# A change to a kernel

A Trainium2 kernel in raw Bass. Each change is traced through the code before it is run; then its result is given, and at the end why.

## The inputs

From the reference program:

~~~python
D_MODEL = 1024
BATCH = 1
SEQ = 512
DEPTH = 2
GRID_W = 64
CTX_LEN = 256
HEAD_DIM = 64
D_CONV = 512
CONV_K = 31
NA_HEADS = 8
NA_MAX_ROWS = 8
NA_COLS = 16
WA_HEADS = 8
WA_KV_HEADS = 2
WA_WINDOW = 128
WA_BLOCK = 128
ROPE_BASE = 10000.0
EPS = 1e-6
D_NA = NA_HEADS * HEAD_DIM
D_WA = WA_HEADS * HEAD_DIM
D_WA_KV = WA_KV_HEADS * HEAD_DIM
SPLIT_SIZES = (2 * D_CONV, D_CONV, D_NA, D_NA, D_NA, D_NA, D_WA, D_WA_KV, D_WA_KV, D_WA, 3 * D_MODEL)
D_IN = sum(SPLIT_SIZES)
SPLIT_POINTS = tuple(int(v) for v in np.cumsum(SPLIT_SIZES)[:-1])
SPLIT_STARTS = (0,) + SPLIT_POINTS
N_MIXERS = 2
LRU_WIDTH = 1280
LRU_BLOCKS = 10
LRU_BLOCK_W = LRU_WIDTH // LRU_BLOCKS
LRU_CONV = 4
LRU_C = 8.0
N_HEADS = 16
N_KV = 4
GROUP = N_HEADS // N_KV
N_BRANCH = 3
CMP_BLOCK = 32
CMP_STRIDE = 16
CMP_HIDDEN = 256
SEL_BLOCK = 64
N_SELECT = 8
WINDOW = 512
Q_BLOCK = 64
FORCED_BONUS = 1e4
NEG = -1e30
Q_COLS = N_HEADS * HEAD_DIM
KV_COLS = 2 * N_KV * HEAD_DIM
D_FF = 3072
FFN_CONV = 3
def setup_inputs(seed=0):
    out = dict(first_inputs(seed))
    for name, value in second_inputs(seed + 1).items():
        if name != "x":
            out[name + "_2"] = value
    return out
def setup_inputs(seed=0):
    import zlib
    import numpy as np
    out = dict(_drawn_inputs(seed))
    spreads = {}
    factors = {'norm_g': 8.0,
     'b_ada': 3.615,
     'conv_b': 8.0,
     'cln_g': 8.0,
     'cln_b': 8.0,
     'na_q_norm': 8.0,
     'na_k_norm': 8.0,
     'na_rpb': 8.0,
     'wa_q_norm': 8.0,
     'wa_k_norm': 8.0,
     'wa_sink': 8.0,
     'lru_gate_b_2': 180.096,
     'nsa_cmp_b1_2': 64.0,
     'ffn_conv_b_2': 30.648,
     'lru_norm_g_2': 64.0,
     'lru_conv_b_2': 64.0,
     'lru_gate_w_2': 47.424,
     'lru_a_param_2': 62.04,
     'nsa_norm_g_2': 8.0,
     'nsa_w_in_2': 3.337,
     'nsa_cmp_pos_2': 8.0,
     'nsa_cmp_w1_2': 5.437,
     'nsa_cmp_w2_2': 4.496,
     'nsa_w_out_2': 3.132,
     'ffn_norm_g_2': 8.0,
     'lru_w_in_2': 8.0,
     'lru_conv_w_2': 8.0,
     'lru_w_out_2': 8.0}
    for name, (base, spread) in spreads.items():
        noise = np.random.default_rng([zlib.crc32(name.encode()), seed]).standard_normal(out[name].shape)
        drawn = base * np.exp(spread * noise) if base else spread * noise
        out[name] = jnp.asarray(drawn.astype(out[name].dtype))
    for name, factor in factors.items():
        out[name] = (out[name] * factor).astype(out[name].dtype)
    return out
~~~

## The kernel

This version passes the check below. Parts that the changes do not touch are left out, as marked.

~~~python
import itertools
import math
from contextlib import ExitStack
import numpy as np
import concourse.bass as bass
from concourse import mybir
F32 = mybir.dt.float32
F32R = mybir.dt.float32r
ALU = mybir.AluOpType
ACT = mybir.ActivationFunctionType
AX = mybir.AxisListType
S = 512
NCTX = 256
NT = S + NCTX
# ... lines 15 to 18 left out
NSPL = 3
# ... lines 20 to 34 left out
SM_N = _n
# ... lines 36 to 57 left out
    def did(self, name, *keys, by=1):
        n = self.count[name] = self.count.get(name, 0) + by
        self.latest[name.split("_")[0]] = (name, n)
        for k in keys:
            self.at.setdefault(k, []).append((name, n))
        return self.sem(name), by
# ... lines 64 to 66 left out
    def due(self, who, *keys):
        need, seen = {}, self.seen.setdefault(who, {})
        for k in listed(keys):
            for name, n in (self.known[k] if self.known is not None else ()):
                if n > seen.get(name, 0):
                    need[name] = seen[name] = n
        return [(self.sem(name), n) for name, n in sorted(need.items())]
# ... lines 74 to 77 left out
        self.slot, self.after = {}, {}
    def take(self, name):
        i = self.idle.pop(0)
        self.slot[name], self.after[name] = i, self.free[i]
# ... lines 82 to 98 left out
        self.banks, self.free, self.held, self.after = banks, free, {}, {}
    def take(self, name, which):
        self.held[name] = which
        self.after[name] = listed([self.free[i] for i in which])
# ... lines 103 to 110 left out
    def then_inc(self, sem, by): return self
    def wait_ge(self, sem, n): return self
    def matmul(self, *a, **k): return self
    def transpose(self, *a, **k): return self
    def activation(self, *a, **k): return self
    def preload_act_table_set(self, *a): return self
    def tensor_copy(self, *a, **k): return self
    def tensor_tensor(self, *a, **k): return self
# ... lines 119 to 124 left out
    def memset(self, *a, **k): return self
    def dma_start(self, *a, **k): return self
# ... lines 127 to 135 left out
NTK, RX = (NT, S), (R768, R512)
# ... lines 137 to 140 left out
def score_parts(L, br):
    return NA_CTX + (WA_WIN if br else NA_WIN) + (CTX_Q if L == 0 else [])
# ... lines 143 to 189 left out
LAST = ("f", 1)
BORDER = ("root", ("o", 0))
class Plan:
# ... lines 193 to 195 left out
        self.W, self.wj, self.parts = [], {}, {}
# ... lines 197 to 199 left out
        for L in range(2):
# ... lines 201 to 211 left out
        self.parts[name] = parts
# ... lines 213 to 452 left out
    def attn(self, L, br):
# ... lines 454 to 650 left out
        elif u[0] in ("vt", "gt"):
# ... lines 652 to 762 left out
    def nsa_scores(self):
        parts = [(g, qt, b, kt) for g in range(4) for qt in range(4) for b in range(2) for kt in range(qt + 1)]
# ... lines 765 to 789 left out
def build(nc, t, out):
# ... lines 791 to 793 left out
    with ctx:
# ... lines 795 to 798 left out
        CO = sb("CO", [128, 512])
# ... lines 800 to 817 left out
        OO, QA, QB, KA, KB, VV, QG, PT, AGH, AGL = ({} for _ in range(10))
        MKR, IDR, RC, ER, BS, BT = ([None, None] for _ in range(6))
        for L in range(2):
            with ExitStack() as lay:
                ntk = NTK[L]
# ... lines 823 to 829 left out
                n4 = 4 * ntk
                CC[L], = placed(0, ("C", [128, 4, ntk], F32))
                Y[L], = placed(4 * n4, ("Y", [128, 8, ntk], F32))
                CSG[L], = placed(n4, ("SG", [128, 4, ntk], F32))
                CGH[L], CGL[L] = placed(2 * n4, ("CGh", [128, 4, ntk], F32R), ("CGl", [128, 4, ntk], F32R))
                def operands(br):
                    return [(f"QA{br}", [128, 2, ntk], F32R), (f"QB{br}", [128, 2, ntk], F32R), (f"KA{br}", [128, 2, NT], F32R), (f"KB{br}", [128, 2, NT], F32R)]
                def shared(br):
                    return [(f"V{br}", [128, 6, 192], F32), (f"Pa{br}", [128, 512], F32), (f"Pb{br}", [128, 512], F32)]
                def set_of(br, a, b):
                    QA[L, br], QB[L, br], KA[L, br], KB[L, br] = a
                    VV[L, br], pa, pb = b
                    PT[L, br] = [pa, pb]
                OO[L, 0], = placed(n4, ("O0", [128, 4, ntk], F32))
                AGH[L, 0], AGL[L, 0] = placed(2 * n4, ("Gh0", [128, 4, ntk], F32R), ("Gl0", [128, 4, ntk], F32R))
                pad = NT + 45 if L == 0 else S + 30
                got = placed(2 * n4, *operands(0), *shared(0), ("QG0", [128, 1], F32), ("BS", [128, 4, 256], F32), ("BT", [128, 1024], F32), *[(f"AP{i}", [128, pad], F32) for i in range(4)])
                set_of(0, got[0:4], got[4:7])
# ... lines 848 to 855 stand in the diff
                    v, pa, pb = shared(1)
                    low = placed(n4, v, pa, *more[0:2])
                    high = placed(6 * n4, *operands(1), pb, more[2], *rest)
# ... lines 859 to 865 stand in the diff
        with ExitStack() as p2:
            RG = sb("RG", [128, 10, S], F32, p2)
            XS = [sb(f"XS{i}", [128, 2, S], F32R, p2) for i in range(3)]
        with ExitStack() as p2:
            Q2 = [sb(f"Q2{i}", [128, 4, S], F32R, p2) for i in range(2)]
            PTN = [sb(f"PTN{i}", [128, 512], F32, p2) for i in range(4)]
# ... lines 872 to 916 left out
        did, due, here = E.did, E.due, E.here
        P = Plan([PS[:, i, :] for i in range(4)], [STAT[:, i, :] for i in range(8)], T, U)
# ... lines 919 to 921 left out
        def sm(name, a=0, n=None):
            o, w = SM_AT[name]
            return smc(o + a, o + a + (w - a if n is None else n))
# ... lines 925 to 933 left out
        half = {j: i % NSPL for i, j in enumerate(rounded)}
        earlier = {j: ("wfree", rounded[i - NSPL]) if i >= NSPL else None for i, j in enumerate(rounded)}
        def sp_loads(sp, upto):
            while done["sync"] <= min(upto, len(P.W) - 1):
# ... lines 938 to 941 left out
                sp.dma_start(RAW[j % NRAW][:, 0:n], t[name][i, :, c0:c0 + n]).then_inc(*did(f"q_w{j % NRAW}", ("raw", j), by=16))
                done["sync"] += 1
        def act_split(act, upto):
            while done["act"] <= min(upto, len(P.W) - 1):
                j = done["act"]
                n, how = P.W[j][3:5]
                if how and how != POOLED:
                    for w in due("act", ("raw", j), earlier[j]):
                        act.wait_ge(*w)
                    act.activation(WH[half[j]][:, 0:n], RAW[j % NRAW][:, 0:n], ACT.Copy).then_inc(*did("act_whi", ("whi", j)))
                done["act"] += 1
        def dve_split(dve, upto):
            while done["dve"] <= min(upto, len(P.W) - 1):
                j = done["dve"]
                n, how = P.W[j][3:5]
                if how == 1:
                    for w in due("dve", ("whi", j)):
                        dve.wait_ge(*w)
                    dve.tensor_tensor(WL[half[j]][:, 0:n], RAW[j % NRAW][:, 0:n], WH[half[j]][:, 0:n].bitcast(F32), ALU.subtract).then_inc(*did("dve_wlo", ("wlo", j)))
                done["dve"] += 1
        def pool_split(pool, its):
            for j in its:
# ... lines 964 to 967 left out
                pool.tensor_tensor(WL[half[j]][:, 0:n], RAW[j % NRAW][:, 0:n], WH[half[j]][:, 0:n].bitcast(F32), ALU.subtract).then_inc(*did("pool_wlo", ("wlo", j), ("turn", done["turn"])))
        def pool_weights(pool, upto):
            while done["pool"] <= min(upto, len(P.W) - 1):
                j = done["pool"]
                n, how = P.W[j][3:5]
                if how == POOLED:
                    for w in due("pool", ("raw", j), earlier[j], ("turn", done["turn"])):
                        pool.wait_ge(*w)
                    pool.tensor_copy(WH[half[j]][:, 0:n], RAW[j % NRAW][:, 0:n]).then_inc(*did("pool_whi", ("whi", j)))
                    pool_split(pool, [j])
                done["pool"] += 1
        def ahead(name, part=0):
            return P.wj[name, part] + NSPL - 1
        def pe_linear(pe, name, rhs, ranges, need, among=None):
            ps = pairs.of(name)
            parts = P.parts[name]
            total, seen = sum(len(ks) for _, ks in parts), 0
            for part, (_, ks) in enumerate(parts):
# ... lines 986 to 1000 left out
                mm.then_inc(*did("pe_lin", ("wfree", j), ("lin", name) if part == len(parts) - 1 else ("linpart", name, part)))
# ... lines 1002 to 1009 left out
        def dve_square(dve, sq, k):
            last, b = buf(("sqt", sq, k - 1)), buf(("sqt", sq, k))
            for a0, n, c in RANGES[sq]:
                for w in due("dve", ("sqx", sq, k - 1), ("sqx", sq, k), ("sqa", sq, k - 1) if k > 1 else None):
                    dve.wait_ge(*w)
                dve.tensor_tensor(b[:, a0:a0 + n], b[:, a0:a0 + n], last[:, a0:a0 + n], ALU.add).then_inc(*did("dve_sq", ("sqa", sq, k)))
        def pe_square(pe, sq, k, parts=None):
# ... lines 1017 to 1023 left out
        def act_rsqrt(act, rs, n, load=True):
# ... lines 1025 to 1032 left out
            for i, h in enumerate(hs):
                for w in due("act", (rs, "ln", i)):
                    act.wait_ge(*w)
                act.activation(y[:, h], y[:, h], ACT.Exp, scale=-0.5).then_inc(*did("act_rs", (rs, "exp", i)))
# ... lines 1037 to 1082 left out
        def act_rms(act, sq, hh, bias_of, split=None):
            for k in range(8):
# ... lines 1085 to 1087 left out
                for q, (a0, n, c) in enumerate(R768 if sq == "in" else R512):
# ... lines 1089 to 1092 left out
                    else:
                        act.activation(hh[:, k, a0:a0 + n], h[:, a0:a0 + n], ACT.Identity, bias=bias_of(k, q)).then_inc(*did("act_h", ("hh", sq, k, q)))
# ... lines 1095 to 1104 left out
        def act_root1(act, q):
# ... lines 1106 to 1111 left out
            act.activation(y, y, ACT.Exp, scale=-0.5).then_inc(*did("act_rs", ("r1", q, 2)))
# ... lines 1113 to 1129 left out
        def act_context(act, k):
            for w in due("act", ("hxc", k)):
                act.wait_ge(*w)
            act.activation(HH[1][:, k, S:NT], context(k), ACT.Identity, bias=MODS[1][:, k, 1:2]).then_inc(*did("act_h", ("hhc", k)))
# ... lines 1134 to 1153 left out
        def sp_begin(sp):
            sp.dma_start(SMA[:, :], t["sm"][:, 0:SM_1]).then_inc(*did("q_sm", ("sm",), by=16))
            sp.dma_start(CO[:, :], t["co"][:, :]).then_inc(*did("q_co", ("co",), by=16))
            for i in range(32):
                for w in due("sync", ("mm0", i - NMOD) if i >= NMOD else None):
                    sp.wait_ge(*w)
                sp.dma_start(MW[i % NMOD][:, :], t["w_ada0"][i, :, :]).then_inc(*did(f"q_mw{i % NMOD}", ("mw", i), by=16))
                if i == 27:
                    sp_loads(sp, 1)
        def pool_begin(pool):
            pool.memset(EPSC[:, :], EPS).then_inc(*did("pool_set", ("eps",), ("turn", 0)))
# ... lines 1165 to 1203 left out
        def act_row0(act, c):
            for w in due("act", ("mm0", 8 * c + 7), ("turn0", c - 2) if c >= 2 else None):
                act.wait_ge(*w)
            act.activation(ROW[0:2, c % 2, :], rows0(c)[0:2, :], ACT.Copy).then_inc(*did("act_row", ("row0", c)))
# ... lines 1208 to 1220 left out
        def act_mod_end(act, c):
            ps = pairs.of(("mod", c))
            for g in range(1 if c == 3 else 3 if c >= 0 else 4):
# ... lines 1224 to 1228 left out
                act.activation(buf(name)[0:2, a0:a0 + n], ps[32 * g:32 * g + 2, 0:n], ACT.Copy).then_inc(*did("act_row", ("row", c)))
        def dve_mod_end(dve, c):
# ... lines 1231 to 1237 left out
            dve.tensor_tensor(dst, p3[:, :, 0:2], sm(f"b_ada{L}", m0, n).unsqueeze(2).broadcast_to([128, n, 2]), ALU.add).then_inc(*did("dve_mod", ("modv", c), *[x for x in (key, gate) if x]))
        def act_begin(act):
            for i in range(6):
                src = t["x"][128 * i:128 * i + 128, :] if i < 4 else t["ctx"][128 * (i - 4):128 * (i - 4) + 128, :]
                act.dma_start(XT[i][:, :], src).then_inc(*did(f"q_xt{i}", ("xt", i), by=16))
            for w in due("act", ("sm",)):
                act.wait_ge(*w)
            act.activation(CS[:, :], sm("cc"), ACT.Silu).then_inc(*did("act_cs", ("cs",)))
# ... lines 1246 to 1256 left out
            act.activation(NM[:, 16:22], NM[:, 16:22], ACT.Exp, scale=-0.5).then_inc(*did("act_rs", ("root0", 2)))
            act_row0(act, 1)
            act_rms(act, "in", HH[0], lambda k, q: MODS[0][:, k, q:q + 1], (2, 1))
        def dve_begin(dve):
            for w in due("dve", ("sm",)):
                dve.wait_ge(*w)
            dve.tensor_scalar(B1, sm("b_ada0", 8, 8), 1.0, None, ALU.add).then_inc(*did("dve_mod", ("b1",)))
# ... lines 1264 to 1288 left out
        def dve_turn0(dve, c):
# ... lines 1290 to 1292 left out
            dve.tensor_tensor(MODS[0][:, 2 * c:2 * c + 2, :], ps[:, 0:4].rearrange("p (k q) -> p k q", k=2), sm("b_ada0", 2 * c, 2).unsqueeze(2).broadcast_to([128, 2, 2]), ALU.add).then_inc(*did("dve_mod", ("sh0", c)))
            for f in range(2):
                k = 2 * c + f
                dve.tensor_scalar(AB[:, k, :], ps[:, 4 + 2 * f:6 + 2 * f], B1[:, k:k + 1], sm("norm_g0", k, 1), ALU.add, ALU.mult).then_inc(*did("dve_mod", ("ab0", c)))
# ... lines 1297 to 1301 left out
        def act_decay(act):
# ... lines 1303 to 1305 left out
            act.activation(C8[:, 1, :], C8[:, 0, :], ACT.Exp, scale=-1.0).then_inc(*did("act_c8", ("c8", 1)))
# ... lines 1307 to 1365 left out
        def pool_conv(pool, L):
# ... lines 1367 to 1369 left out
            for m in range(4):
                pool.memset(APD[L][m][:, :], 0.0).then_inc(*did("pool_set", ("apz", L)))
# ... lines 1372 to 1379 left out
        def act_conv(act, L):
            here("act", ("conv", L))
            for m in range(4):
# ... lines 1383 to 1389 left out
                act.activation(buf(("csg", L, m))[:, 0:NTK[L]], pairs.of(("cb", L, m))[:, 0:NTK[L]], ACT.Sigmoid).then_inc(*did("act_gate", ("csg", L, m)))
# ... lines 1391 to 1393 left out
        def dve_taps(dve, L):
            cw = SM_AT[f"conv_w{L}"][0]
            for group in (((0,), (1,), (2,), (3,)) if L == 0 else ((0, 1), (2, 3))):
                for k in range(31):
                    for m in group:
                        for a0, n, o in segs(L):
                            src, wt = APD[L][m][:, o - 15 + k:o - 15 + k + n], smc(cw + 31 * m + k, cw + 31 * m + k + 1)
                            dst = CC[L][:, m, a0:a0 + n]
                            if k == 0:
                                for w in due("dve", ("glu", L, m)):
                                    dve.wait_ge(*w)
                                dve.tensor_scalar(dst, src, wt, sm(f"conv_b{L}", m, 1), ALU.mult, ALU.add).then_inc(*did("dve_tap", ("tap", L, m, k, a0)))
# ... lines 1406 to 1434 left out
        def act_ln(act, L, u):
            ntk = NTK[L]
            for m in range(4) if u[0] in ("ln1", "ln3") else ():
                if u[0] == "ln1":
                    for w in due("act", ("cenm", L, m), was(("csq", L, m))):
                        act.wait_ge(*w)
                    act.activation(buf(("csq", L, m))[:, 0:ntk], CC[L][:, m, :], ACT.Square).then_inc(*did("act_csq", ("csq", L, m)))
                else:
                    for w in due("act", ("lny", L, m), ("sm",)):
                        act.wait_ge(*w)
                    act.activation(CC[L][:, m, :], CC[L][:, m, :], ACT.Silu, bias=sm(f"cln_b{L}", m, 1), scale=sm(f"cln_g{L}", m, 1)).then_inc(*did("act_ln", ("lns", L, m)))
# ... lines 1446 to 1452 left out
        def dve_ln(dve, L, u):
            ntk = NTK[L]
            sums = buf(("csq", L, 0))[:, 0:ntk]
            if u[0] == "ln0":
                for m in range(1, 4):
# ... lines 1458 to 1460 left out
                    dve.tensor_tensor(sums, first, CC[L][:, m, :], ALU.add).then_inc(*did("dve_cen", ("csum", L, m)))
            if u[0] == "ln1":
                for m in range(4):
                    for w in due("dve", ("mean", L)):
                        dve.wait_ge(*w)
                    dve.scalar_tensor_tensor(CC[L][:, m, :], pairs.of(("mean", L))[:, 0:ntk], -1.0 / 512, CC[L][:, m, :], ALU.mult, ALU.add).then_inc(*did("dve_cen", ("cenm", L, m), ("cen", L)))
                for m in range(1, 4):
                    for w in due("dve", ("csq", L, m), ("csa", L, m - 1) if m > 1 else ("csq", L, 0)):
                        dve.wait_ge(*w)
                    dve.tensor_tensor(sums, sums, buf(("csq", L, m))[:, 0:ntk], ALU.add).then_inc(*did("dve_cen", ("csa", L, m)))
            if u[0] == "ln3":
                for m in range(4):
                    for w in due("dve", (("ln", L), "done")):
                        dve.wait_ge(*w)
                    dve.tensor_tensor(CC[L][:, m, :], CC[L][:, m, :], buf((("ln", L), "y"))[:, 0:ntk], ALU.mult).then_inc(*did("dve_ln", ("lny", L, m)))
            if u[0] == "ln2":
                dve_rsqrt(dve, ("ln", L), pairs.of(("var", L)), ntk, 1.0 / 512, ("csm", L))
            if u[0] == "ln4":
# ... lines 1479 to 1484 left out
                dve.tensor_tensor(CGL[L][:, m, :], CSG[L][:, m, :], CGH[L][:, m, :].bitcast(F32), ALU.subtract).then_inc(*did("dve_g", ("cgl", L, m), *([("attn", L, 1)] if m == 3 else [])))
# ... lines 1486 to 1502 left out
        def slot(br, p, f):
            return p // 2 if br else f
        def out_bank(L, f):
            return PS[:, 2, 512 * f:512 * f + S] if L else PS[:, 2, 0:NT]
# ... lines 1507 to 1520 left out
        def pe_step(pe, L, u):
            nm, k, n = u[1], u[2], u[5]
            ps, j = pairs.of(nm), P.wj[nm, 0]
            hi, lo = WH[half[j]], WL[half[j]]
# ... lines 1525 to 1531 left out
            if k == 0 and nm in KEEP_OWN:
                for w in due("pe", pairs.after[nm], ("co",)):
                    pe.wait_ge(*w)
                spare["part"] = ps[:, 768:1024]
# ... lines 1536 to 1538 left out
            spare["part"] = ps[:, 768:1024] if k < n - 1 else spare.get("mod")
            for a, w_, c in ranges_of(L, nm[0]):
                for q, (wt, x) in enumerate(((hi, xh), (hi, xl), (lo, xh))):
# ... lines 1542 to 1544 left out
        def pe_attn(pe, L, br):
            here("pe", ("attn", L, br))
            B = P.banks[L, br]
            for u in P.orders[L, br]:
# ... lines 1549 to 1553 left out
                elif u[0] == "vt":
                    pe_values(pe, u[1])
                elif u[0] == "max":
                    pe_max(pe, L, br, u, B)
                elif u[0] == "tr":
                    pe_rows(pe, L, br, u, B)
                elif u[0] == "st":
# ... lines 1561 to 1568 stand in the diff
                    pe_tick(pe, *u[1:])
                elif u[0] == "modend":
                    pe_mod_end(pe, u[2])
                elif u == ("split", ("ag", L, br, 0)):
                    here("pe", ("attnout", L, br))
        def pe_norm(pe, L, br, u):
            nm = u[1]
# ... lines 1576 to 1593 left out
        def pe_max(pe, L, br, u, B):
            p, f, j = u[3:]
            tiles, s, ps = maxima(L, br)[j], slot(br, p, f), B.of(u)
            q, keys = [QA[L, br][:, f, 128 * t_:128 * t_ + 128] for t_ in range(NTK[L] // 128)], KA[L, br][:, s, :]
# ... lines 1598 to 1616 left out
        def pe_rows(pe, L, br, u, B):
            p, f, half = u[3:]
            tiles = range(4, 6) if half else range(4)
            for w in due("pe", ("mxs", L, br, p, f, half) if br else [("mx", L, br, p, f, j) for j in ((4,) if half else range(4))], B.after[u]):
                pe.wait_ge(*w)
            for i, t_ in enumerate(tiles):
                mm = pe.transpose(B.of(u)[0:1, 128 * i:128 * i + 128], NM[:, 32 * f + t_:32 * f + t_ + 1], ident)
            mm.then_inc(*did("pe_row", ("rowt",) + u[1:]))
        def pe_scores(pe, L, br, u, B):
            p, f, k = u[3:]
            s, ps = slot(br, p, f), B.of(u)
            parts = score_parts(L, br)[k]
            for w in due("pe", [("row", L, br, p, f, h) for h in range(2 if L == 0 else 1)], B.after[u]):
                pe.wait_ge(*w)
            for key, q0, n, c in parts:
                dst, qa, qb = ps[:, c:c + n], QA[L, br][:, f, :], QB[L, br][0:65, f, :]
# ... lines 1633 to 1645 left out
        def pe_mix_values(pe, L, br, u, B):
            p, f, k = u[3:]
            parts = score_parts(L, br)
            o, pt = out_bank(L, f), PT[L, br][P.pts[L, br].of(("st",) + u[1:])]
            last = len(parts) - (2 if L == 0 else 1)
            for i, (key, q0, n, c) in enumerate(parts[k]):
                b, g = key // 128, slot(br, p, f)
                for w in due("pe", ("ex",) + u[1:], (("av", L, br, 0 if br else p), "out"), ("vone", L, br), B.after["o", L, br, p, f] if k == 0 else None):
                    pe.wait_ge(*w)
# ... lines 1655 to 1671 stand in the diff
            act.activation(KB[L, br][64:65, :, :].rearrange("p s (a n) -> p (s a) n", n=128), ones[64:65, :].unsqueeze(1).broadcast_to([1, 12, 128]), ACT.Copy).then_inc(*did("act_mk", ("kone", L, br)))
            if br:
                for w in due("act", ("attn", L, br), ("wmask", L)):
                    act.wait_ge(*w)
                act.activation(IDR[L][:, :], ident, ACT.Copy).then_inc(*did("act_mk", ("masks", L)))
                act.activation(MKR[L][:, :], PT[L, 1][0][:, 0:256], ACT.Copy).then_inc(*did("act_mk", ("masks", L)))
        def act_attn(act, L, br):
            ntk = NTK[L]
            here("act", ("attn", L, br))
# ... lines 1681 to 1683 left out
            for u in P.orders[L, br]:
# ... lines 1685 to 1698 left out
                elif u[0] == "cgev":
                    for w in due("act", ("lin", nm), [(("ag", L, br, m), "lo") for m in range(4)]):
                        act.wait_ge(*w)
                    act.activation(CSG[L][:, nm[3], :], pairs.of(nm)[:, 0:ntk], ACT.Silu).then_inc(*did("act_gate", ("cgs", L, nm[3])))
                elif u[0] == "yhl":
# ... lines 1704 to 1706 left out
                    act.activation(HH[L][:, k, 0:ntk], Y[L][:, k, :], ACT.Copy).then_inc(*did("act_yh", ("yh", L, k)))
# ... lines 1708 to 1714 left out
                elif u[0] in ("gev", "mgev"):
                    for w in due("act", ("lin", nm), was((nm, "g"))):
                        act.wait_ge(*w)
                    act.activation(buf((nm, "g"))[:, 0:ntk], pairs.of(nm)[:, 0:ntk], ACT.Silu if u[0] == "gev" else ACT.Sigmoid).then_inc(*did("act_gate", (nm, "g")))
                    if nm not in tail:
                        act.preload_act_table_set("natural_log_exp_and_others")
                elif u[0] == "tr":
# ... lines 1722 to 1727 stand in the diff
                    p, f, k = u[3:]
                    n = sum(x[2] for x in score_parts(L, br)[k])
                    biased = not br and 2 <= k < 4
                    R = P.pts[L, br]
                    for w in due("act", ("ba" if biased else "sc",) + u[1:], R.after[u], ("masks", L) if br else ("attn", L, br)):
                        act.wait_ge(*w)
                    act.activation(PT[L, br][R.of(u)][:, 0:n], B.of(u)[:, 0:n], ACT.Exp).then_inc(*did("act_ex", ("ex",) + u[1:]))
# ... lines 1735 to 1742 left out
        def gated(L, br, dst, src):
            n = NTK[L]
# ... lines 1745 to 1747 left out
        def act_norm(act, L, br, u):
# ... lines 1749 to 1756 left out
            for i, h in enumerate((slice(0, n // 2), slice(n // 2, n))):
                for w in due("act", (nm, "sum"), was((nm, "y")), ("eps",)):
                    act.wait_ge(*w)
                act.activation(y[:, h], ps[:, h], ACT.Ln, bias=EPSC[:, 0:1], scale=1.0 / 64).then_inc(*did("act_rs", (nm, "ln", i)))
            for i, h in enumerate((slice(0, n // 2), slice(n // 2, n))):
                for w in due("act", (nm, "ln", i)):
                    act.wait_ge(*w)
                act.activation(y[:, h], y[:, h], ACT.Exp, scale=-0.5).then_inc(*did("act_rs", (nm, "exp", i)))
        def act_out(act, L, br, nm, f):
# ... lines 1766 to 1770 left out
            else:
                to = [(QA[L, br][0:64, 0, 0:n], 0, "h0")] if f == 0 else [(QA[L, br][0:64, 1, 0:n], 64, "h1"), (QB[L, br][0:64, 1, 0:n], 64, "d1")]
            if L and br:
                if kind == "ak":
                    to = to if f == 0 else [(KA[L, br][64:128, 1, 0:n], 64, "p1")] + to
                else:
                    to = to + [(QB[L, br][0:64, 0, 0:n], 0, "p0")] if f == 0 else [(QB[L, br][64:128, 1, 0:n], 64, "p1")] + to
            for dst, at, key in to:
                for w in due("act", done_, scores_read(L, br, p - 1, f), ("attn", L, br)):
                    act.wait_ge(*w)
                act.activation(dst, y[at:at + 64, 0:n], ACT.Copy).then_inc(*did("act_st", (nm, key), (nm, "out", f)))
        def act_rows(act, L, br, u, B):
            p, f, half = u[3:]
            a0, n = (512, 256) if half else (0, 512)
            row = QB[L, br][64:65, f, a0:a0 + n]
            for w in due("act", ("rowt",) + u[1:], (("aq", L, br, p), "out", f)):
                act.wait_ge(*w)
# ... lines 1788 to 1799 stand in the diff
            return out_bank(L, f)[64 - 64 * g:128 - 64 * g, :], OO[L, br][64 * f:64 * f + 64, p, 0:NTK[L]]
        def act_fin(act, L, br, u):
            p, f = u[3:]
            den, r = sums(L, br, u)
            last = ("sk", L, br, p, f) if br else ("pv", L, br, p, f, len(score_parts(L, br)) - 1)
            for w in due("act", last, ("attn", L, br)):
                act.wait_ge(*w)
            act.activation(r, den, ACT.Ln).then_inc(*did("act_fin", ("ln",) + u[1:]))
            for w in due("act", ("ln",) + u[1:]):
                act.wait_ge(*w)
            act.activation(r, r, ACT.Exp, scale=-1.0).then_inc(*did("act_fin", ("r0",) + u[1:]))
        def dve_attn(dve, L, br, tg):
            ntk = NTK[L]
            here("dve", ("attn", L, br))
            B = P.banks[L, br]
            nt = 6 if L == 0 else 4
            for u in P.orders[L, br]:
# ... lines 1817 to 1825 left out
                elif u[0] == "set":
                    for w in due("dve", ("sm",), ("attn", L, br)):
                        dve.wait_ge(*w)
                    dve.tensor_scalar(QG[L, br][:, :], sm(f"wa_q{L}" if br else f"na_q{L}"), 0.125, None, ALU.mult).then_inc(*did("dve_qg", ("qg", L, br)))
# ... lines 1830 to 1847 left out
                    dve.tensor_copy(dst, pairs.of((nm, "t"))[:, 0:NT].rearrange("p (b g d) -> p b g d", b=6, g=2)).then_inc(*did("dve_vt", (nm, "out")))
                elif u[0] == "max":
                    dve_max(dve, L, br, u, B)
                elif u[0] == "st":
                    if not br and 2 <= u[5] < 4:
                        c, ps = 512 * (u[5] - 2), B.of(u)
# ... lines 1854 to 1859 stand in the diff
                    m = nm[3]
                    if m == 0:
                        here("dve", ("attnout", L, br))
                    for (dst, src), (hi, _) in zip(gated(L, br, AGL[L, br][:, m, :], OO[L, br][:, m, :]), gated(L, br, AGH[L, br][:, m, :].bitcast(F32), OO[L, br][:, m, :])):
                        for w in due("dve", (nm, "hi"), ("gated", L, br, m, 0), ("gated", L, br, m, 1), ("attnout", L, br)):
                            dve.wait_ge(*w)
                        dve.tensor_tensor(dst, src, hi, ALU.subtract).then_inc(*did("dve_g", (nm, "lo")))
                elif u[0] == "pjev" and not br:
# ... lines 1868 to 1870 left out
                    dve.tensor_tensor(Y[L][:, m, :], buf((("mg",) + nm[1:], "g"))[:, 0:ntk], pairs.of(nm)[:, 0:ntk], ALU.mult).then_inc(*did("dve_y", ("y", L, 0, m)))
                elif u[0] in ("pjev", "paev"):
                    m, by, key = nm[3], ("cm" if u[0] == "paev" else "mg",) + nm[1:], "yc" if u[0] == "paev" else "yp"
                    sg = buf((by, "g"))[:, 0:ntk]
                    for w in due("dve", ("lin", nm), (by, "g")):
                        dve.wait_ge(*w)
                    dve.tensor_tensor(sg, sg, pairs.of(nm)[:, 0:ntk], ALU.mult).then_inc(*did("dve_y", (key,) + nm[1:]))
# ... lines 1878 to 1880 left out
                elif u[0] == "yhl":
# ... lines 1882 to 1884 left out
                    dve.tensor_tensor(HL[L][:, k, 0:ntk], Y[L][:, k, :], HH[L][:, k, 0:ntk].bitcast(F32), ALU.subtract).then_inc(*did("dve_yl", ("yl", L, k)))
        def dve_norm(dve, L, br, nm):
            n = tokens(L, nm[0])
            q0, y, a, ps = buf((nm, "q")), buf((nm, "y")), buf((nm, "s")), pairs.of((nm, "p2"))
            gain = sm(f"wa_k{L}" if br else f"na_k{L}") if nm[0] == "ak" else QG[L, br][:, 0:1]
            hs = list(enumerate((slice(0, n // 2), slice(n // 2, n))))
# ... lines 1891 to 1906 left out
        def dve_rotate(dve, L, nm):
# ... lines 1908 to 1910 left out
            dve.tensor_tensor(b[:, 0:S], p3[:, 0:S], RC[L][:, S:2 * S], ALU.mult).then_inc(*did("dve_q", (nm, "b")))
            dve.tensor_tensor(q0[:, 0:S], q0[:, 0:S], RC[L][:, 0:S], ALU.mult).then_inc(*did("dve_q", (nm, "c")))
# ... lines 1913 to 1925 left out
        def dve_max(dve, L, br, u, B):
# ... lines 1927 to 1935 left out
            elif t_ < 0:
# ... lines 1937 to 1939 left out
                dve.scalar_tensor_tensor(mx[:, 0:4], mx[:, 0:4], sm(f"sink{L}", 2 * p + f, 1), mx[:, 8:12], ALU.max, ALU.max).then_inc(*did("dve_mx", ("mxs", L, br, p, f, 0)))
            elif t_ == 4:
                dve.tensor_reduce(mx[:, 4:6], ps.rearrange("p (a n) -> p a n", a=2), AX.X, ALU.max).then_inc(*did("dve_mx", ("mx",) + u[1:]))
                if br:
                    for w in due("dve", ("mx",) + u[1:]):
                        dve.wait_ge(*w)
                    dve.tensor_scalar(mx[:, 4:6], mx[:, 4:6], sm(f"sink{L}", 2 * p + f, 1), None, ALU.max).then_inc(*did("dve_mx", ("mxs", L, br, p, f, 1)))
            else:
                dve.tensor_reduce(mx[:, t_:t_ + 1], ps[:, 0:128 + window(br, t_)[0][1]], AX.X, ALU.max).then_inc(*did("dve_mx", ("mx",) + u[1:]))
        def dve_fin(dve, L, br, u):
            p, f = u[3:]
            g = slot(br, p, f)
            den, r = sums(L, br, u)
            for w in due("dve", ("r0",) + u[1:]):
                dve.wait_ge(*w)
            dve.tensor_tensor(den, den, r, ALU.mult).then_inc(*did("dve_fin", ("r1",) + u[1:]))
            for w in due("dve", ("r1",) + u[1:]):
                dve.wait_ge(*w)
            dve.scalar_tensor_tensor(r, den, -2.0, r, ALU.add, ALU.mult).then_inc(*did("dve_fin", ("r2",) + u[1:]))
            for w in due("dve", ("r2",) + u[1:]):
                dve.wait_ge(*w)
            dve.scalar_tensor_tensor(r, out_bank(L, f)[64 * g:64 * g + 64, :], -1.0, r, ALU.mult, ALU.mult).then_inc(*did("dve_fin", ("fin",) + u[1:]))
        def pool_attn(pool, L, br):
            ntk = NTK[L]
            pool_weights(pool, P.wj[("ak", L, br, 0), 0] + 1)
            here("pool", ("attn", L, br))
# ... lines 1966 to 1973 stand in the diff
            for u in P.orders[L, br]:
                nm = u[1]
                if u[0] == "lin":
                    if u[2] == 0:
                        pool_weights(pool, ahead(nm))
                elif u[0] == "out" and not (L and br):
# ... lines 1980 to 1984 left out
                    else:
                        to = [(QB[L, br][64:128, 1, 0:n], 64, "p1")] if f else [(QB[L, br][0:64, 0, 0:n], 0, "p0")]
# ... lines 1987 to 1997 left out
                elif u[0] == "gate":
# ... lines 1999 to 2001 left out
                    both_ = [(by_col(o[:, 0:S]), natural(sg[:, 0:S]))] + ([(o[:, S:ntk], sg[:, S:ntk])] if ntk > S else []) if not br else [(o[:, 0:ntk], sg[:, 0:ntk])]
# ... lines 2003 to 2007 left out
        def pool_bias_by_query(pool, L, h, freed):
            for w in due("pool", freed):
                pool.wait_ge(*w)
            pool.dma_start(BS[L][:, :, :], t[f"bs{L}"][h, :, :].rearrange("p (k n) -> p k n", k=4)).then_inc(*did("q_bs", ("stab", L, h), by=16))
        def pool_bias_by_key(pool, L, h, freed):
            for w in due("pool", freed):
                pool.wait_ge(*w)
            pool.dma_start(BT[L][:, :], t[f"bt{L}"][h, :, :]).then_inc(*did("q_bt", ("btab", L, h), by=16))
        def sp_attn(sp, L):
# ... lines 2017 to 2019 left out
            sp.dma_start(RC[L][:, :], t["rope"][:, :]).then_inc(*did("q_rc", ("rope", L), by=16))
            sp.dma_start(PT[L, 1][0][:, 0:256], t["wmask"][:, :]).then_inc(*did("q_mk", ("wmask", L), by=16))
        def sp_lru(sp):
# ... lines 2023 to 2025 left out
            sp.dma_start(SM[:, :], t["sm"][:, SM_1:]).then_inc(*did("q_sm2", ("sm2",), by=16))
# ... lines 2027 to 2062 left out
        def dve_mix(dve, L):
# ... lines 2064 to 2072 left out
            for m in range(8):
# ... lines 2074 to 2080 left out
                if (L, m) == (0, 4):
                    for q in range(2):
                        for w in due("dve", ("mods",), ("sm",)):
                            dve.wait_ge(*w)
                        dve.scalar_tensor_tensor(AB[:, :, q], MODS[1][:, 8:16, q], 1.0, sm("norm_g1"), ALU.add, ALU.mult).then_inc(*did("dve_ab", ("ab", 1)))
# ... lines 2086 to 2120 left out
        def act_next(act, sq, m):
            if sq in NEXT:
# ... lines 2123 to 2125 left out
                act.activation(xh[:, m, :], X[:, m, 0:S], ACT.Identity, scale=sm(NEXT[sq], m, 1)).then_inc(*did("act_h", ("xh", sq, m)))
            act_square(act, sq, m, ("x2", sq, m))
            if sq == LAST:
# ... lines 2129 to 2131 left out
                act.activation(y, X[:, m, 0:S], ACT.Identity, scale=sm("final_g", m, 1)).then_inc(*did("act_fy", ("fy", m)))
# ... lines 2133 to 2146 left out
        def dve_next(dve, sq, m):
# ... lines 2148 to 2150 left out
            dve.scalar_tensor_tensor(xl[:, m, :], X[:, m, 0:S], sm(NEXT[sq], m, 1), xh[:, m, :].bitcast(F32), ALU.mult, ALU.subtract).then_inc(*did("dve_h", ("xl", sq, m)))
# ... lines 2152 to 2269 left out
        def act_gates(act, m):
# ... lines 2271 to 2274 left out
            act.activation(RG[:, m, :], pp[:, 0:S], ACT.Sigmoid, bias=sm("gate_b", m, 1)).then_inc(*did("act_rg", ("rgate", m)))
            act.activation(IG[:, m, :], pp[:, 512:1024], ACT.Sigmoid, bias=sm("gate_b", 10 + m, 1)).then_inc(*did("act_rg", ("igate", m)))
# ... lines 2277 to 2279 left out
        def act_decays(act, group, upto):
            for m in group:
                for w in due("act", ("tanh", m)):
                    act.wait_ge(*w)
                act.activation(RG[:, m, :], RG[:, m, :], ACT.Exp, scale=C8[:, 6, m:m + 1]).then_inc(*did("act_th", ("rexp", m)))
# ... lines 2285 to 2341 left out
        def dve_taken(dve, m):
# ... lines 2343 to 2352 left out
            dve.tensor_scalar(xc, pa[:, 0:S], smc(cw + 4 * m, cw + 4 * m + 1), sm("lru_conv_b", m, 1), ALU.mult, ALU.add).then_inc(*did("dve_c", (nm, "c", 0)))
# ... lines 2354 to 2390 left out
        def sp_nsa(sp):
# ... lines 2392 to 2394 left out
            sp.dma_start(TB[:, :], t["ntab"][:, :]).then_inc(*did("q_tb", ("tb",), by=16))
            sp.dma_start(CW2[:, :], t["cmp_w2"][:, :]).then_inc(*did("q_cw2", ("cw2",), by=16))
            for b in range(2):
                sp.dma_start(PC[b][64:128, :], t["nkc"][b, :, :]).then_inc(*did(f"q_kc{b}", ("nkc", b), by=16))
            sp.dma_start(MKN[:, :], t["nmask"][:, :]).then_inc(*did("q_nm", ("nmask",), by=16))
            sp.dma_start(QSL[:, :], t["qsl"][:, :]).then_inc(*did("q_qs", ("qsl",), by=16))
            sp.dma_start(QCO[64:128, :, :], t["qco"][:, :].rearrange("p (h t) -> p h t", h=16)).then_inc(*did("q_qc", ("qco",), by=16))
            sp.dma_start(RV[:, :], t["rowok"][:, :]).then_inc(*did("q_rv", ("rv",), by=16))
        def pool_nsa(pool):
# ... lines 2404 to 2409 left out
            pool.memset(CF[:, :, 504:544], 0.0).then_inc(*did("pool_set", ("cfz",)))
            pool.memset(VB[:, :, :], 0.0).then_inc(*did("pool_set", ("vz",), ("pool", "n", 0)))
            turn = 0
            for u in P.norder:
# ... lines 2414 to 2416 left out
                elif u[0] == "q0":
# ... lines 2418 to 2421 left out
                    pool.tensor_copy(by_tile(Q2[0][64:128, :, :], qt), QCO[64:128, 0:4, qt:qt + 1].broadcast_to([64, 4, 128])).then_inc(*did("pool_q", ("q0c", qt), ("pool", "n", turn)))
                elif u == ("k2", 0):
                    for qt in range(2):
                        for w in due("pool", u):
                            pool.wait_ge(*w)
                        pool.dma_start(PC[qt][:, :], t["ctab"][qt, :, :]).then_inc(*did(f"q_pc{qt}", ("cb", qt), by=16))
                elif u[0] == "ct" and u[1] < 2:
# ... lines 2429 to 2431 left out
                    pool.dma_start(PC[qt][:, :], t["ctab"][qt + 2, :, :]).then_inc(*did(f"q_pc{qt}", ("cb", qt + 2), by=16))
                elif u[0] == "ct":
# ... lines 2434 to 2436 left out
                    pool.dma_start(PC[b][64:128, :], t["nkc"][b, :, :]).then_inc(*did(f"q_pc{b}", ("nkc2", b), by=16))
                elif u[0] == "q2":
# ... lines 2439 to 2448 left out
                    pool.tensor_copy(to[64:128, :, :].rearrange("p h (t q) -> p h t q", t=4), QCO[64:128, 4 * g:4 * g + 4, :].unsqueeze(3).broadcast_to([64, 4, 4, 128])).then_inc(*did("pool_q", ("q2c", g), ("pool", "n", turn)))
# ... lines 2450 to 2630 left out
                    act.activation(by_tile(Q2[g % 2][64:68, :, :], qt), mbank.of(u)[0:4, 0:512].rearrange("p (h q) -> p h q", h=4), ACT.Copy).then_inc(*did("act_row", ("nrow", g, qt)))
# ... lines 2632 to 2855 left out
        def pe_end(pe):
            sums, early, late = pairs.of(("sq", LAST)), buf(("sqt", LAST, 6)), buf(("sqt", LAST, 7))
# ... lines 2858 to 2959 left out
def constants():
    co = np.zeros((128, 512), np.float32)
# ... lines 2962 to 3009 left out
def neighbours(rpb):
    c, r = np.arange(512) // 8, np.arange(512) % 8
    c0 = np.clip(c - 8, 0, 48)
    def bias(q, k):
# ... lines 3014 to 3029 left out
def layout(i):
# ... lines 3031 to 3047 left out
    sm = np.zeros((128, SM_N), np.float32)
# ... lines 3049 to 3094 left out
~~~

## The check

Each version is built for the chip and then run in the instruction-level simulator with its race detector on. The run must end, and the outputs must be finite and agree with the reference within bounds. A version can fail by a data race, a semaphore race, a deadlock, NaN or inf, wrong values, a read of memory that it has not written, or a refusal by the build. The simulator fills memory that was never written with NaN and refuses most reads of bytes that still belong to an earlier tile.

## Change 1, to the kernel above

~~~diff
--- before.py
+++ after.py
@@ -848,8 +848,8 @@
                 QG[L, 0], BS[L], BT[L], APD[L] = got[7], got[8], got[9], got[10:14]
                 OO[L, 1], = placed(0, ("O1", [128, 4, ntk], F32))
                 AGH[L, 1], AGL[L, 1] = placed(n4, ("Gh1", [128, 4, ntk], F32R), ("Gl1", [128, 4, ntk], F32R))
-                more = [("ID", [128, 128], F32R), ("MK", [128, 256], F32R), ("Ea", [128, 512], F32)]
-                rest = [("RC", [128, 1024], F32), ("QG1", [128, 1], F32), ("Eb", [128, 256], F32)]
+                more = [("ID", [128, 128], F32R), ("MK", [128, 256], F32R), ("Ea", [128, ntk // 2], F32)]
+                rest = [("RC", [128, 1024], F32), ("QG1", [128, 1], F32)]
                 if L == 0:
                     got = placed(n4, *operands(1), *shared(1), *more) + placed(6 * n4, *rest)
                 else:
@@ -859,7 +859,7 @@
                     got = high[0:4] + low[0:2] + [high[4]] + low[2:4] + high[5:]
                 set_of(1, got[0:4], got[4:7])
                 IDR[L], MKR[L], RC[L], QG[L, 1] = got[7], got[8], got[10], got[11]
-                ER[L] = [got[9], got[12]]
+                ER[L] = got[9]
         both.close()
         U = [sb(f"U{i}", [128, 516]) for i in range(6)]
         SM = sb("SM", [128, SM_N - SM_1])
@@ -1561,8 +1561,6 @@
                     pe_scores(pe, L, br, u, B)
                 elif u[0] == "pv":
                     pe_mix_values(pe, L, br, u, B)
-                elif u[0] == "sink":
-                    pe_sink(pe, L, br, u)
                 elif u[0] in ("ln1", "lnv"):
                     pe_ln(pe, L, u)
                 elif u[0] == "tick":
@@ -1655,17 +1653,9 @@
                 dst, src = (o[:, 0:S].rearrange("p (t n) -> p t n", t=4)[:, 0:4:3, :], pt[:, c:c + n].rearrange("p (t n) -> p t n", t=2)) if q0 is None else (o[:, q0:q0 + n], pt[:, c:c + n])
                 ctx_q = q0 == S
                 first = i == 0 if ctx_q else k == 0
-                end = (i == 1 if ctx_q else k == last and i == len(parts[k]) - 1) and not br
+                end = i == 1 if ctx_q else k == last and i == len(parts[k]) - 1
                 mm = pe.matmul(dst, VV[L, br][:, b, 64 * g:64 * g + 128], src, start=first, stop=end)
             mm.then_inc(*did("pe_pv", ("pv",) + u[1:]))
-        def pe_sink(pe, L, br, u):
-            p, f = u[3:]
-            pick = CO[:, 192:320] if slot(br, p, f) else CO[:, 256:384]
-            for half, (a0, n, c) in enumerate(RX[L]):
-                for w in due("pe", [("es", L, br, p, f, h) for h in range(2 if L == 0 else 1)], ("co",)):
-                    pe.wait_ge(*w)
-                mm = pe.matmul(out_bank(L, f)[:, a0:a0 + n], pick, ER[L][half][:, 0:n], start=False, stop=True)
-            mm.then_inc(*did("pe_pv", ("sk",) + u[1:]))
         def act_set(act, L, br):
             for w in due("act", ("attn", L, br), ("co",)):
                 act.wait_ge(*w)
@@ -1722,6 +1712,8 @@
                     act_rows(act, L, br, u, B)
                 elif u[0] == "es":
                     act_sink(act, L, br, u)
+                elif u[0] == "pv" and br and u[5] == 2:
+                    act_sink_exp(act, L, br, u[3], u[4])
                 elif u[0] == "fin":
                     act_fin(act, L, br, u)
                 elif u[0] == "st":
@@ -1788,12 +1780,16 @@
             act.activation(row, B.of(u)[0:1, 0:n], ACT.Copy, scale=-1.0).then_inc(*did("act_row", ("row",) + u[1:]))
         def act_sink(act, L, br, u):
             p, f = u[3:]
-            before = ("sk", L, br, p, 0) if f else ("sk", L, br, p - 1, 1) if p else ("ez", L)
-            for half, (a0, n, c) in enumerate(RX[L]):
-                row = QB[L, br][64:65, f, a0:a0 + n]
-                for w in due("act", ("row", L, br, p, f, half), before):
+            before = ("sk", L, br, p, 0) if f else ("sk", L, br, p - 1, 1) if p else ("attn", L, br)
+            n = NTK[L] // 2
+            for half in range(2):
+                for w in due("act", [("row", L, br, p, f, h) for h in range(2 - L)], before):
                     act.wait_ge(*w)
-                act.activation(ER[L][half][64:65, 0:n], row.bitcast(F32), ACT.Exp, bias=sm(f"sink{L}", 2 * p + f, 1)[64:65, :]).then_inc(*did("act_row", ("es", L, br, p, f, half)))
+                act.dma_start(ER[L][64 * half:64 * half + 64, :], QB[L, br][64:65, f, n * half:n * half + n].bitcast(F32).unsqueeze(1).broadcast_to([1, 64, n])).then_inc(*did(f"q_es{half}", ("spread", L, br, p, f), by=16))
+        def act_sink_exp(act, L, br, p, f):
+            for w in due("act", ("spread", L, br, p, f)):
+                act.wait_ge(*w)
+            act.activation(ER[L][:, :], ER[L][:, :], ACT.Exp, bias=sm(f"sink{L}", 2 * p + f, 1)).then_inc(*did("act_row", ("es", L, br, p, f)))
         def sums(L, br, u):
             p, f = u[3:]
             g = slot(br, p, f)
@@ -1854,6 +1850,14 @@
                         for w in due("dve", ("sc",) + u[1:], ("btab", L, 2 * u[3] + u[4])):
                             dve.wait_ge(*w)
                         dve.tensor_tensor(ps, ps, BT[L][:, c:c + 512], ALU.add).then_inc(*did("dve_ba", ("ba",) + u[1:]))
+                elif u[0] == "sink":
+                    p, f = u[3:]
+                    den, n = sums(L, br, u)[0], ntk // 2
+                    for half in range(2):
+                        for w in due("dve", ("pv", L, br, p, f, len(score_parts(L, br)) - 1), ("es", L, br, p, f)):
+                            dve.wait_ge(*w)
+                        part = den[:, n * half:n * half + n]
+                        dve.tensor_tensor(part, part, ER[L][64 * half:64 * half + 64, :], ALU.add).then_inc(*did("dve_sk", ("sk", L, br, p, f)))
                 elif u[0] == "fin":
                     dve_fin(dve, L, br, u)
                 elif u[0] == "split":
@@ -1966,8 +1970,6 @@
             for w in due("pool", ("attn", L, br)):
                 pool.wait_ge(*w)
             pool.memset(VV[L, br][:, :, 64:128], 1.0).then_inc(*did("pool_set", ("vone", L, br)))
-            for e in ER[L][0:2 - L] if br else ():
-                pool.memset(e[:, :], 0.0).then_inc(*did("pool_set", ("ez", L)))
             if not br:
                 pool_bias_by_query(pool, L, 0, ("attn", L, br))
                 pool_bias_by_key(pool, L, 0, ("attn", L, br))
~~~

### Trace

1. The diff, in order.
 - "Ea" becomes [128, ntk // 2], "Eb" goes, and `ER[L]` is one tensor.
 - PE loses the "sink" branch and `pe_sink`; `end` loses `and not br`.
 - ACT gains `act_sink_exp` at unit "pv", k == 2, and `act_sink` becomes two DMAs on q_es0 and q_es1.
 - DVE gains a "sink" branch that adds into `den` on dve_sk.
 - Pool loses the ER memsets and key ("ez", L).

2. Indices of `got`. For L=0: operands 0 to 3, V/Pa/Pb 4 to 6, ID 7, MK 8, Ea 9, then RC 10, QG1 11. For L=1, `high` is QA QB KA KB Pb Ea RC QG1, and `got` gives ID 7, MK 8, Ea = high[5] at 9, RC 10, QG1 11. Every name lands on its own tensor, and index 12 is no longer used.

3. Addresses, in fp32 elements, taking `placed` offsets as the layout lines suggest. L=0: n4 = 3072, Y[0] is 12288..18432; the br=1 block is 3072 + 1536*4 + 1152 + 1024 + 128 + 256 + 384 = 12160, still below Y. RC[0] stays at 18432.
 L=1: n4 = 2048, high starts at 12288; QA and QB 2048, KA and KB 3072, Pb 512, Ea 256, so RC[1] starts at 18176, where it used to start at 18432. Does it now cover the last 256 elements of Y[0]? It does. The loader is `sp_attn`, whose waits (2017 to 2019) are left out. They stand before both its DMAs, and the wmask DMA goes to PT[1,1][0] at 3200..3712, inside CSG[1] (2048..4096). CSG[1] is last read by the subtraction that signals ("attn", L, 1), so that DMA already has to follow layer 1's gated conv, which itself depends on layer 0's output. RC[1] comes under the same waits. The overlap closes on that inference, with the wait itself unseen.

4. First spread, L=0, br=1, p=0, f=0. n = 384. The waits are both ("row", 0, 1, 0, 0, h) and ("attn", 0, 1). Row halves 0:512 and 512:768 are ACT's own writes, but the explicit wait on their completion covers the DMA read. The source slices are 0:384 and 384:768 of partition 64; destinations are partitions 0..63 and 64..127. All 128x384 elements are written before the exp, so the missing memset leaves no unwritten byte.
 For L=1, `range(2 - L)` waits for half 0 only, which is the whole 512-column row; n = 256.

5. DMA legality. The source is [1, 64, n] with a step of 0 in the middle, in one partition; the destination is [64, n], dim 0 stepping partitions. Both are F32 after the bitcast, so no cast is asked of the ACT queue. "DMA: Bandwidth & Descriptors" in the Trainium skill permits a source that repeats and forbids only a destination that does. The two shapes differ by a leading 1 with equal element order; whether the builder accepts that is not shown by any printed line, so it stays a risk.

6. Semaphores. Each DMA adds 16 to its own q_es0 or q_es1, and both are recorded under ("spread", L, br, p, f), so the wait covers both. Can two DMAs on one of them be in flight? The spread of f=1 waits for ("sk", L, br, p, 0); that add waited for "es", whose exp waited for the full spread. The next p waits for ("sk", L, br, p - 1, 1). At most one is in flight per semaphore. The same chain keeps a new spread from overwriting ER while DVE reads it.

7. Could `act_rows` for p+1 overwrite QB row 64 while the spread of p is reading? ACT waits for the spread at pv k=2 of (p, f). Each PT has two buffers, so "st" with k=4 needs pv k=2 freed; if the window tiles make three parts after two context parts, k=4 exists and sits after pv k=2. The row for p+1 follows the scores of p. The part lists and orders are left out, but the dependency points the safe way.

8. Deadlock. ACT at pv k=2 needs unit "es" of the same (p, f) to have been walked already; the old code only needed it before "sink". The order lies in left-out lines of `Plan`, so its place cannot be confirmed. The wait of `es(p,1)` on sk(p,0) existed before, and sk(p,0) still needs only the last pv of (p,0) and its own es. DVE does this work at the same "sink" unit at which PE did. No cycle appears in the printed lines.

9. Values. The exp covers [128, n] with `sm(f"sink{L}", 2 * p + f, 1)`, a column `dve_max` already uses over all 128 partitions. row is -max and max includes the sink, so each exp is at most 1 up to rounding. `den` is partitions 64..127 for slot 0 and 0..63 for slot 1, where the ones columns of V accumulate. DVE adds ER half 0 to den[0:n] and half 1 to den[n:2n], covering 768 or 512 columns once. The context queries of L=0 get the sink too, as the removed loop over RX gave them.

10. Operand rules and banks. The add has one PSUM input and one SBUF input, and a 4-byte PSUM output. The two-SBUF-input quadrant hazard needs two SBUF tensors, so it does not arise; `dve_fin` already pairs PSUM and SBUF at other start partitions.
 DVE waits for the last pv, and "TensorE: Matmul & The Clock Gate" states that matmuls complete in program order, so all earlier pv pieces have landed. L=1 uses separate banks for f=0 and f=1. `act_fin` waits for both increments under "sk" before its Ln.

11. Accumulation flags. The old sink matmul carried stop=True over every column; now only the last piece, and i == 1 for context queries, carries it. "PSUM — Partial Sum Buffer" says the last flag has no observable effect, and start on k == 0 is unchanged. DVE's write leaves the bits alone; the next k == 0 starts afresh. No matmul accumulates after the add.

12. Weighing. No certain fault was found. The riskiest new access is the spread DMA of QB row 64 into ER; the row, sk and attn waits in `act_sink` close its start, and `for w in due("act", ("spread", L, br, p, f))` closes its end. What remains open is the shape pair in that DMA, the place of "es" ahead of pv k=2, and the moved RC[1]. The forecast is a pass.

Verdict before the run: it passes the check (chance of passing: 76 in 100).

### Result

The version passed the check. It also gave the right result on a Trainium2 chip.

## Why change 1 passed

A near version was refused by the build:

~~~text
ValueError: Cannot broadcast partition dimension for SBTensorHandle or PSumTensorHandle
  line 2914, in scalar_program: act_mix(act, 0)
  line 2052, in act_mix: act_attn(act, L, 1)
  line 1714, in act_attn: act_sink(act, L, br, u)
  line 1788, in act_sink: act.dma_start(ER[L][64 * half:64 * half + 64, :], QB[L, br][64:65, f, n * half:n * half + n].bitcast(F32).broadcast_to([64, n])).then_inc(*did(f"q_es{half}", ("spread", L, br, p, f), by=16))
~~~

From that version to this one:

~~~diff
--- before.py
+++ after.py
@@ -1786,5 +1786,5 @@
                 for w in due("act", [("row", L, br, p, f, h) for h in range(2 - L)], before):
                     act.wait_ge(*w)
-                act.dma_start(ER[L][64 * half:64 * half + 64, :], QB[L, br][64:65, f, n * half:n * half + n].bitcast(F32).broadcast_to([64, n])).then_inc(*did(f"q_es{half}", ("spread", L, br, p, f), by=16))
+                act.dma_start(ER[L][64 * half:64 * half + 64, :], QB[L, br][64:65, f, n * half:n * half + n].bitcast(F32).unsqueeze(1).broadcast_to([1, 64, n])).then_inc(*did(f"q_es{half}", ("spread", L, br, p, f), by=16))
         def act_sink_exp(act, L, br, p, f):
             for w in due("act", ("spread", L, br, p, f)):
~~~

The easiest place to break is the new copy of one row onto 64 partitions in `act_sink`. The source is `QB[L, br][64:65, f, ...]`, a single partition. The passing line writes `.unsqueeze(1).broadcast_to([1, 64, n])`: dim 0 stays one partition and the repeat of 64 is a later dim of step 0. The near version differs only there, with `.broadcast_to([64, n])`, which stretches dim 0 itself; its build stopped with "Cannot broadcast partition dimension for SBTensorHandle or PSumTensorHandle". That rule comes from the message. The Trainium skill's DMA page adds that a source may repeat while a destination may not, and each destination `ER[L][64 * half:64 * half + 64, :]` names its elements once.

The order around ER holds by printed waits. The spread waits for every row half and for `before`, which is the previous "sk" (for the first spread, ("attn", L, br)), so ER is not overwritten while DVE adds it. Each of the two semaphores has one DMA in flight, and `act_sink_exp` waits for both under "spread". The two DMAs fill all 128 partitions and `ntk // 2` columns, so the removed memset leaves nothing unwritten. DVE adds after the last pv and the exp, and `act_fin` waits for "sk".

The trace in hindsight. The deciding step is 5: it found the [1, 64, n] source against the [64, n] destination and saw that dim 0 is not stretched, but it left acceptance open, and the pass settles that. Steps 3, 7 and 8 rested on left-out lines: the waits in `sp_attn`, the part lists, and the order of "es" ahead of pv k=2. The pass shows no deadlock at that order and no race seen over the moved RC[1] in the simulator; the chip run gave the right result but does not by itself prove that overlap ordered. Step 3's sums recount: 12160, 18432 and 18176.

To carry over. When a DMA spreads one SBUF partition over many, check that the source's dim 0 stays at one partition and the repeat is a later step-0 dim. Then check that the waits cover the row's writers, both halves' completion and the buffer's last reader.
